# A change to a kernel

A Trainium2 kernel in Tile. Each change is traced through the code before it is run; then its result is given, and at the end why.

## The inputs

From the reference program:

~~~python
D_MODEL = 1024
BATCH = 1
SEQ = 256
DEPTH = 2
HEAD_DIM = 64
A_WIDTH = D_MODEL // 2
A_HEADS = A_WIDTH // HEAD_DIM
DILATED_BRANCHES = ((128, 1), (512, 4), (2048, 16))
BLOCK = 128
B_WIDTH = D_MODEL // 2
B_GROUPS = 4
B_GROUP_CH = B_WIDTH // B_GROUPS
CHUNK = 128
C_WIDTH = D_MODEL // 2
CONV_WIDTH = 31
D_WIDTH = D_MODEL // 2
D_HEADS = D_WIDTH // HEAD_DIM
N_BUCKETS = 32
MAX_DISTANCE = 2048
N_GROUPS = 4
EXPERTS_PER_GROUP = 4
N_EXPERTS = N_GROUPS * EXPERTS_PER_GROUP
EXPERT_TOP_K = 2
D_EXPERT = D_MODEL // 2
EPS = 1e-6
NEG = -1e30
N_EVEN = (DEPTH + 1) // 2
N_ODD = DEPTH // 2
DEPTH_2 = 1
GRID_W = 64
D_A = D_MODEL
A_BLOCKS = 16
A_BW = D_A // A_BLOCKS
CONV_W = 4
RG_C = 8.0
N_HEADS = 16
D_B = N_HEADS * HEAD_DIM
WIN_R = 8
WIN_C = 16
IN_SPLITS = (D_A, D_A, D_B, D_B, D_B, D_B, D_MODEL, D_MODEL)
IN_COLS = sum(IN_SPLITS)
_drawn_inputs = setup_inputs
def setup_inputs(seed=0):
    out = dict(first_inputs(seed))
    for name, value in second_inputs(seed + 1).items():
        if name != "x":
            out[name + "_2"] = value
    return out
def setup_inputs(seed=0):
    import zlib
    import numpy as np
    out = dict(_drawn_inputs(seed))
    spreads = {}
    factors = {'ev_gmlp_ln_g': 3.842,
     'ev_gmlp_ln_b': 8.0,
     'ev_b_s': 2.827,
     'od_b_dw': 7.937,
     'od_conv_ln_g': 2.678,
     'od_conv_ln_b': 8.0,
     'moe_b_group': 8.0,
     'moe_b_router': 8.0,
     'g_pre_2': 3.391,
     'b_r_f_2': 50.764,
     'b_i_f_2': 29.635,
     'b_r_b_2': 59.419,
     'b_i_b_2': 29.833,
     'rpb_2': 8.0,
     'g_final_2': 8.53,
     'conv_b_2': 4.234}
    for name, (base, spread) in spreads.items():
        noise = np.random.default_rng([zlib.crc32(name.encode()), seed]).standard_normal(out[name].shape)
        drawn = base * np.exp(spread * noise) if base else spread * noise
        out[name] = __import__('jax').numpy.asarray(drawn.astype(out[name].dtype))
    for name, factor in factors.items():
        out[name] = (out[name] * factor).astype(out[name].dtype)
    return out
~~~

## The kernel

This version passes the check below. Parts that the changes do not touch are left out, as marked.

~~~python
import math
from contextlib import ExitStack
import numpy as np
import concourse.bass as bass
import concourse.tile as tile
from concourse import mybir
from concourse._compat import with_exitstack
F32 = mybir.dt.float32
F32R = mybir.dt.float32r
BF = mybir.dt.bfloat16
I32 = mybir.dt.int32
AF = mybir.ActivationFunctionType
OP = mybir.AluOpType
AX = mybir.AxisListType
THREE = {mybir.EngineType.PE, mybir.EngineType.DVE, mybir.EngineType.Activation}
PSUM = bass.MemoryType.PSUM
P = 128
D = 1024
NT = 256
KD = D // P
EPS = 1e-6
NEG = -1e30
RING = 12
RING2 = 4
RINGM = 4
RINGX = 1
LAST = 11
# ... lines 28 to 32 left out
TAPS = 5
TAPS2 = 6
TAPSV = 4
LRU = 2
FB = 2
FC = 2
FD = 1
WARM1 = 0
GA = {2: (0, 4), 3: (4, 8), **{e: (2 * (e % 4), 2 * (e % 4) + 2) for e in range(4, 12)}}
PAIR = [("b2_z", t) for t in range(4, 8)]
W = (0, 0, 8, 0, 0, 0, 0)
QKA = (0, 1, 2, 3)
SQD = ((1, 1),)
TRB = "BD"
WARM2 = 0
F1 = 2
PIN = 7
# ... lines 50 to 52 left out
WL = 3
F2 = 0
DVS = (0, 2, 2, 2, 2, 2, 2, 2, 2, 2, 2, 2, 2, 2, 2, 2)
def _t5_bucket(dist):
    d = np.maximum(dist, 1).astype(np.float32)
    large = 16 + (np.log(d / 16) / np.log(2048 / 16) * 16).astype(np.int32)
    return np.where(dist < 16, dist, np.minimum(large, 31)).astype(np.int32)
def _ada(w, first=range(8)):
    n = w.shape[1] // 256
    order = [*first, *range(12, 20), *range(8, 12), *range(20, 24)] if n == 24 else range(n)
    return w.reshape(KD, P, n, 256).transpose(2, 1, 0, 3)[list(order)]
def _ws(w):
    k, n = w.shape[0] // P, w.shape[1] // 256
    return w.reshape(k, P, n, 2, P).transpose(2, 1, 3, 0, 4)
def _ts(w):
    n = w.shape[1] // 512
    return w.reshape(2, 4, P, n, 512).transpose(3, 0, 2, 1, 4).reshape(2 * n, P, 4, 512)
def _col(v):
    return v.reshape(-1, P).T
COLS = {}
# ... lines 73 to 80 left out
NCOLS = _at
def _layout(i):
    A = {}
# ... lines 84 to 144 left out
def model(ctx: ExitStack, tc: tile.TileContext, A, out, stop=None):
    nc = tc.nc
    V, S, T, G = nc.vector, nc.scalar, nc.tensor, nc.gpsimd
    cst = ctx.enter_context(tc.tile_pool(name="cst", bufs=1, reuse_waits="tile"))
    ringp = ctx.enter_context(tc.tile_pool(name="ring", bufs=RING2, reuse_waits="tile"))
    ps = ctx.enter_context(tc.tile_pool(name="ps", bufs=2, space=PSUM, reuse_waits="tile"))
    def bank(tag, name, shape=(P, 512), dt=F32):
        return ps.tile(list(shape), dt, name=name, tag=tag)
    plan, tiles = [], {}
    state = {"half": 0, "loaded": 0, "taken": 0, "freed": 0, "small": 0, "rings": ([], [], [], [])}
    pools = {}
    def flat(ap):
        return ap.rearrange("p a b -> p (a b)") if len(ap.shape) == 3 else (
            ap.rearrange("p a b c -> p (a b c)") if len(ap.shape) == 4 else ap)
    def rings(j):
        if j >= state["small"]:
            return [1]
        open_ = [g for g, n in ((2, "ringm"), (3, "ringx")) if any(a <= j < a + 96 for a in state["moe"]) and n in pools]
        return open_ + ([0] if j >= state["small"] - LAST else [0, 1])
    def load():
        while state["loaded"] < len(plan):
# ... lines 166 to 172 left out
            w = (ringb, ringp, pools.get("ringm"), pools.get("ringx"))[g].tile([P, 2048], F32, name="ring", tag="ring")
# ... lines 174 to 176 left out
    def take(*what):
        assert plan[state["taken"]][0] == what, (plan[state["taken"]][0], what)
        w = tiles.pop(state["taken"])
        state["taken"] += 1
        return w
    def free(n=1):
        state["freed"] += n
        load()
    def moe_plan(l):
        return [((f"moe{l}", e, t), A[f"moe{l}"][e, t]) for e in range(16) for t in range(6)]
    def some(n, a, b):
        return [((n, t), A[n][t]) for t in range(a, b)]
    L0 = [("ev_q", 0, 1, 1), ("ev_q", 1, 1, 1), ("ev_v", 0, 2, 2), ("ev_q", 2, 1, 1), ("ev_q", 3, 1, 1), ("ev_q", 4, 1, 1), ("ev_q", 5, 1, 1), ("ev_v", 2, 2, 2)]
    L1 = [("od_q", t, 1, n) for t, n in ((0, 1), (1, 1), (2, 1), (4, 1), (5, 0), (6, 1), (7, 1))] + [("od_v", 0, 2, 0), ("od_q", 3, 1, 0)]
    def mixed(parts, name, ahead=0):
        out, t = some(name, 8, 8 + ahead), 8 + ahead
        for n, a, step, fills in parts:
            out += some(n, a, a + step) + some(name, t, t + fills)
            t += fills
        return out + some(name, t, 24)
# ... lines 197 to 208 left out
    cols = cst.tile([P, NCOLS], F32, name="cols")
    nc.sync.dma_start(cols, A["cols"])
    def col(n, k=None):
        a, w = COLS[n]
        return cols[:, a:a + w] if k is None else cols[:, a + k:a + k + 1]
    x = [cst.tile([P, D], F32, name=f"x{t}") for t in range(2)]
    for t in range(2):
        nc.sync.dma_start(x[t], A["x"][t * P:(t + 1) * P])
    jp = cst.tile([P, P], F32, name="jp")
    G.iota(jp, pattern=[[1, P]], base=0, channel_multiplier=-1, allow_small_or_imprecise_dtypes=True)
    ident = cst.tile([P, P], F32, name="ident")
    V.tensor_scalar(ident, jp, 0.0, None, op0=OP.is_equal)
    eps = cst.tile([P, 1], F32, name="eps")
    V.memset(eps, EPS)
    ssq = cst.tile([P, 2, 2], F32, name="ssq")
    ssq2 = cst.tile([P, 2, 2], F32, name="ssq2")
    identr = cst.tile([P, P], F32R, name="identr")
    V.tensor_copy(identr, ident)
    identb = cst.tile([P, P], BF, name="identb")
    V.tensor_copy(identb, ident)
    tri = cst.tile([P, P], BF, name="tri")
    V.tensor_scalar(tri, jp, 0.0, None, op0=OP.is_gt)
    onesb = cst.tile([P, P], BF, name="onesb")
    V.memset(onesb, 1.0)
    iota64 = cst.tile([P, 64], F32, name="iota64")
    G.iota(iota64, pattern=[[1, 64]], base=1, channel_multiplier=0, allow_small_or_imprecise_dtypes=True)
    slot = cst.tile([P, 1], F32, name="slot")
    for h in range(2):
        G.iota(slot[64 * h:64 * h + 64], pattern=[[0, 1]], base=1, channel_multiplier=1, allow_small_or_imprecise_dtypes=True)
    w4 = cst.tile([P, 4], F32, name="w4")
    G.iota(w4, pattern=[[-1, 4]], base=4, channel_multiplier=0, allow_small_or_imprecise_dtypes=True)
    par = cst.tile([P, 2, 4], F32, name="par")
# ... lines 241 to 244 left out
    rbias = cst.tile([P, 2, 20], F32, name="rbias")
    sc_ = cst.tile([P, 16], F32, name="silu_c")
# ... lines 247 to 249 left out
    zc = cst.tile([P, KD, 39], F32, name="zc")
    V.memset(zc, 0.0)
    def use_c(ci):
        V.tensor_copy(zc[:, :, 7], sc_[:, 8 * ci:8 * ci + 8])
    use_c(0)
    sel8 = cst.tile([P, 8], F32, name="sel8")
    V.tensor_reduce(sel8, ident.rearrange("p (j n) -> p n j", j=4)[:, 0:8], axis=AX.X, op=OP.add)
    lam = cst.tile([P, 16], F32, name="lam")
    sn = cst.tile([P, 16], F32, name="sn")
    sp_ = cst.tile([P, 16], F32, name="sp_")
    sn2 = cst.tile([P, 16], F32, name="sn2")
    le = cst.tile([P, 16], F32, name="le")
# ... lines 262 to 278 left out
    def bcast(dst, src, by=G):
        n = dst.shape[0]
        by.dma_start(dst, bass.AP(tensor=src.tensor, offset=src.offset, ap=[[0, n], [1, src.shape[-1]]]))
    wk = ctx.enter_context(tc.tile_pool(name="wk", bufs=2, reuse_waits="tile"))
    adap = ctx.enter_context(tc.tile_pool(name="ada", bufs=1, reuse_waits="tile"))
    big = ExitStack()
    ctx.enter_context(big)
    ringb = big.enter_context(tc.tile_pool(name="ringb", bufs=RING - RING2, reuse_waits="tile"))
    load()
    fill = {"gen": iter(()), "tag": "A", "hook": lambda: None}
    def ada_rows(p, w, r, start=True, stop=True):
        for k in range(KD):
            j = k % 4
            T.matmul(p[32 * j:32 * j + 32, :256], zc[:, k, 7 - r:39 - r], w[:, k], start=start and k < 4, stop=stop and k >= 4,
                     skip_group_check=True)
    def ada(name, t0, cols, ends=()):
        tile_of = lambda t: take(name, t0 + t).rearrange("p (k n) -> p k n", k=KD)
        for n, done in cols:
            p = bank(fill["tag"][0], "ada")
            for t in range(n):
                ada_rows(p, tile_of(t), t, t == 0, t == n - 1)
                if t == n - 1:
                    e = adap.tile([P, 256], F32, name="e", tag="e")
# ... lines 302 to 311 left out
        for t, end in enumerate(ends):
# ... lines 313 to 316 left out
            e = adap.tile([P, 256], F32, name="e", tag="e")
# ... lines 318 to 325 left out
        def part(a, b, k):
            def done(p):
                n = a.shape[1]
                at = slice(k, k + n)
                V.tensor_tensor(pairs(b), p[:, 0:n // 2], pairs(col(bsh)[:, at]), op=OP.add)
                V.tensor_tensor(pairs(a), p[:, n // 2:n], pairs(col(bsc)[:, at]), op=OP.add)
                V.scalar_tensor_tensor(a, a, 1.0, col(g)[:, at], op0=OP.add, op1=OP.mult)
            return n_tiles(a), done
# ... lines 334 to 337 left out
    def ada_row(row):
        def to_row(t):
            def end(p, e):
                cs = slice(256 * t, 256 * t + 256)
                T.matmul(p, sel8[:, 0:1].to_broadcast([P, P]), e, start=True, stop=True)
                V.tensor_tensor(row[:, cs], p, row[:, cs], op=OP.add)
            return end
        return [to_row(t) for t in range(4)]
    def ada_dup(row):
        def to_row(t):
            def end(p, e):
                r, cs = slice(64 * (t // 2), 64 * (t // 2) + 64), slice(256 * (t % 2), 256 * (t % 2) + 256)
                T.matmul(p[r], sel8[:, 0:1].to_broadcast([P, 64]), e, start=True, stop=True)
                V.tensor_tensor(row[r, cs], p[r], row[r, cs], op=OP.add)
            return end
        return [to_row(t) for t in range(4)]
    def spread(row, c):
        for h in range(2):
            p = bank("A", "row")
            for k in range(4):
                T.matmul(p[:, k * P:k * P + P], c[:, 4 * h + k:4 * h + k + 1].to_broadcast([P, P]), ident, start=True, stop=True)
            S.activation(row[:, h * 512:h * 512 + 512], p, AF.Copy)
    def fill_with(name, t0, tag, cols, ends=()):
        fill["gen"], fill["tag"] = ada(name, t0, cols, ends), tag
    def some_fill(n=99):
        for _ in range(n):
            if next(fill["gen"], 1):
                break
    mod = {}
    for n in ("a1_0", "b1_0"):
        mod[n] = tuple(cst.tile([P, 4], F32, name=f"{n}_{h}") for h in range(2))
    for n in ("a2_0", "b2_0", "a1_1", "b1_1", "a2_1", "b2_1", "a_2", "b_2"):
        mod[n] = cst.tile([P, 8], F32, name=n)
    g1row = cst.tile([P, D], F32, name="g1row")
    g2dup = cst.tile([P, 512], F32, name="g2dup")
    lk = lambda: pools["lk"]
    def split(w):
        h = pools["hl"].tile([P, 1024], F32R, name="wh", tag="wh")
        if fill.get("dve") and (fill["dve"] > 1 or state["half"] % 2):
            V.tensor_copy(h, w)
        else:
            S.activation(h, w, AF.Copy)
        state["half"] += 1
        l = pools["hl"].tile([P, 1024], F32R, name="wl", tag="wl", bufs=WL)
        V.tensor_tensor(l, w, h.bitcast(F32), op=OP.subtract)
        return h, l
    def proj_ws(what, xh, xl, evac, yh=None, yl=None):
# ... lines 385 to 387 left out
        for c in range(2):
            if c and yh is not None:
                xh, xl = yh, yl
            h, l = parts[c]
# ... lines 392 to 399 left out
    def half_ts(name, t, p, kk, xh, xl, after=None):
        w = take(name, t)
        def products(q, ts):
            h, l = parts[q]
            for c in range(2):
                k = 4 * kk + 2 * q + c
                hk, lk = h[:, c * 512:c * 512 + 512], l[:, c * 512:c * 512 + 512]
                for t in ts:
                    n = slice(t * P, t * P + P)
                    T.matmul(p[t], xh[:, k, n], hk, start=k == 0, stop=False)
                    T.matmul(p[t], xl[:, k, n], hk, start=False, stop=False)
                    T.matmul(p[t], xh[:, k, n], lk, start=False, stop=k == KD - 1)
        parts = []
        for q in range(2):
            parts.append(split(w[:, q * 1024:q * 1024 + 1024]))
            fill["hook"]()
            if after is None:
                products(q, (0, 1))
        if after is not None:
            for t in range(2):
                for q in range(2):
# ... lines 421 to 423 left out
    def proj_ts(name, t0, xh, xl, evac):
        p = [bank("A", "pt0"), bank("A", "pt1")]
        for kk in range(2):
            half_ts(name, t0 + kk, p, kk, xh, xl)
        for t in range(2):
            evac(t, p[t])
    def rsqrt(dst, v, up=0):
        n = v.shape[1]
        i = wk.tile([P, n], I32, name="ri")
        t = wk.tile([P, n], F32, name="rt")
        vs = wk.tile([P, 3, n], F32, name="rv")
        s0 = up - 3
        V.tensor_scalar(i, v.bitcast(I32), 1, None, op0=OP.arith_shift_right)
        V.tensor_scalar(vs[:, 0], v, 4.0 ** -s0, None, op0=OP.mult)
# ... lines 438 to 447 left out
    def square(t, hh, to=None, src=None):
        j = wk.tile([P, 512], F32, name="junk", tag="junk", bufs=1)
        src = x[t][:, hh * 512:hh * 512 + 512] if src is None else src
        return S.activation(j, src, AF.Square, accum_out=(ssq if to is None else to)[:, t, hh:hh + 1])
    def norm_scale():
        ss = wk.tile([P, 2], F32, name="ss")
        rs = wk.tile([P, 2], F32, name="rs")
        V.scalar_tensor_tensor(ss, ssq[:, :, 0], D * EPS, ssq[:, :, 1], op0=OP.add, op1=OP.add)
        rsqrt(rs, ss, 5)
        return rs
    def to_hT(src, rs, a, b, xh, xl, on_act=(), between=None):
        at = lambda v, k: v[k // 4][:, k % 4:k % 4 + 1] if isinstance(v, tuple) else v[:, k:k + 1]
        dg = lk().tile([P, 2, P], F32, name="dg", bufs=1)
        for t in range(2):
            first = V.tensor_scalar(dg[:, t], ident, rs[:, t:t + 1], None, op0=OP.mult)
        if between:
            between()
        fs = {}
        def low(k):
            V.tensor_tensor(xl[:, k], fs[k], xh[:, k].bitcast(F32), op=OP.subtract)
        for k in range(KD):
# ... lines 469 to 474 left out
            fs[k] = lk().tile([P, NT], F32, name="hf")
# ... lines 476 to 484 left out
    def out_proj(name, oh, ol, between=None, midway=lambda: None):
        def ev(hh, t, p):
            tmp = lk().tile([P, 512], F32, name="t1", bufs=1)
            cs = slice(hh * 512, hh * 512 + 512)
            V.tensor_tensor(tmp, p, g1row[:, cs], op=OP.mult)
            V.tensor_tensor(x[t][:, cs], x[t][:, cs], tmp, op=OP.add)
            square(t, hh)
        if between is None:
            for hh in range(2):
                proj_ts(name, 2 * hh, oh, ol, lambda t, p, hh=hh: ev(hh, t, p))
                if hh == 0:
                    midway()
        else:
            p = [[bank(g, "pt0"), bank(g, "pt1")] for g in "AC"]
            between()
            for hh in range(2):
                half_ts(name, 2 * hh, p[hh], 0, oh, ol)
            for hh in range(2):
                half_ts(name, 2 * hh + 1, p[hh], 1, oh, ol)
                for t in range(2):
                    ev(hh, t, p[hh][t])
                if hh == 0:
                    midway()
    def moe_consts(l):
        a2, b2 = mod[f"a2_{l}"], mod[f"b2_{l}"]
        wr = cst.tile([P, KD, 20], F32, name="wr", tag="wr")
        lb = cst.tile([P, 20], F32, name="lb", tag="lb")
        nc.sync.dma_start(wr, A[f"rt{l}"])
        p = bank("A", "rbias")[:, :20]
        for k in range(KD):
            T.matmul(p, b2[:, k:k + 1].to_broadcast([P, P]), wr[:, k], start=k == 0, stop=k == KD - 1)
        V.tensor_tensor(lb, p, rbias[:, l], op=OP.add)
        V.tensor_tensor(wr, wr, a2[:, :, None].to_broadcast([P, KD, 20]), op=OP.mult)
        return wr, lb
# ... lines 519 to 537 left out
    def open_ring(l):
        pools["ringm"] = more_ring.enter_context(tc.tile_pool(name=f"ringm{l}", bufs=RINGM, side="right", reuse_waits="tile"))
        state["rings"][2].clear()
        load()
    def moe(l, wr, lb, pl, late):
        a2, b2 = mod[f"a2_{l}"], mod[f"b2_{l}"]
        with more_ring, tc.tile_pool(name=f"moe{l}", bufs=1, reuse_waits="tile") as mp, \
                tc.tile_pool(name=f"moew{l}", bufs=2, reuse_waits="tile") as mw, ExitStack() as order2, ExitStack() as order:
            order.enter_context(tc.manual_schedule(engines=THREE))
            if RINGX:
                pools["ringx"] = order2.enter_context(tc.tile_pool(name=f"ringx{l}", bufs=RINGX, reuse_waits="tile"))
                state["rings"][3].clear()
                load()
            sm = lambda shape, n, dt=F32: mp.tile([P] + shape, dt, name=n)
            th = mp.tile([P, 2, D], F32R, name="th")
            tl = mp.tile([P, 2, D], F32R, name="tl")
            xT = mw.tile([P, KD, NT], F32, name="xT", tag="xg")[:, 0:4]
            zerob = mw.tile([P, 512], BF, name="zerob", tag="yf", bufs=1)
            V.memset(zerob, 0.0)
            def warm(n):
                if n:
                    p = bank("A", "warm")
                    for _ in range(n):
                        T.matmul(p, zerob[:, :P], zerob, start=True, stop=True, skip_group_check=True)
# ... lines 562 to 574 left out
            def low(t):
                V.scalar_tensor_tensor(tl[:, t], x[t], rs[:, t:t + 1], th[:, t].bitcast(F32), op0=OP.mult, op1=OP.subtract)
# ... lines 577 to 592 left out
            def group():
                got["g"] = yield from top(lg[:, :, 0:4], "g")
            def experts():
                le = lg[:, :, 4:].rearrange("p t (g e) -> p t g e", g=4)
                m1, o1 = yield from top(le, "1", [4])
                e2 = sm([2, 4, 4], "e2")
                V.scalar_tensor_tensor(e2, o1, -3e38, le, op0=OP.mult, op1=OP.add)
                yield
                got["e"] = (m1, o1, *(yield from top(e2, "2", [4])))
            chains = [experts(), group()]
            while chains:
                chains = [c for c in chains if next(c, 1) is None]
            (gm, og), (m1, o1, mm2, o2) = got["g"], got["e"]
            se = sm([2, 4, 4], "se")
# ... lines 607 to 624 left out
            gw = sm([2], "gw")
            gc = sm([8], "gc")
            gates = sm([2, 16], "gates")
            def route_done():
# ... lines 629 to 647 left out
            def places(g):
                oh = mw.tile([P, 2, 4, 64], F32R, name="oh", bufs=1)
                for t in range(2):
                    V.tensor_tensor(oh[:, t], iota64[:, None, :].to_broadcast([P, 4, 64]),
                                    r[:, t, 4 * g:4 * g + 4, None].to_broadcast([P, 4, 64]), op=OP.is_equal)
                return oh
            def gather(oh, dst, ks, high_first=False):
                banks = [bank("A", "gat") for _ in range(len(ks) // 2)]
                parts = [(0, th), (0, tl), (1, th), (1, tl)]
                for ns in (((0, 1, 2), (3,)) if high_first else ((0, 1, 2, 3),)):
# ... lines 658 to 669 left out
            def slot_gates(g, oh):
                pg = bank("B", "pg")[:, :8].rearrange("p (i e) -> p i e", i=2)
                for i in range(2):
                    for t in range(2):
                        T.matmul(pg[:, i], oh[:, t, 2 * i:2 * i + 2].bitcast(F32), gates[:, t, 4 * g:4 * g + 4], start=t == 0, stop=t == 1)
                gs = mw.tile([P, 2, 4], F32, name="gs")
                V.tensor_tensor(gs, pg, par, op=OP.mult)
                V.tensor_reduce(gc[:, 2 * g:2 * g + 2], gs, axis=AX.X, op=OP.add)
            def oht_of(e, off):
                p = bank("B", "oht")[:, :256]
                for t in range(2):
                    T.matmul(p[:, t * P:t * P + P], rb[:, t, e:e + 1].to_broadcast([P, P]), identb, start=True, stop=True)
                o = mw.tile([P, NT], F32R, name="oht")
                V.tensor_scalar(o, p, off, None, op0=OP.is_equal)
                return o
            def up(e, w, xg, hh, midway=lambda: None):
                u0 = 64 * (e % 2)
                us, gs_ = slice(u0, u0 + 64), slice(64 - u0, 128 - u0)
                p = bank("A", "gu")[:, :256]
                wg = w[2 * hh].rearrange("p (k n) -> p k n", k=KD)
                wu = w[2 * hh + 1].rearrange("p (k n) -> p k n", k=KD)
                for k in range(KD):
                    T.matmul(p[gs_], xg[:, k], wg[:, k], start=k == 0, stop=k == KD - 1)
                    T.matmul(p[us], xg[:, k], wu[:, k], start=k == 0, stop=k == KD - 1)
                    if k == 3:
                        midway()
                return p
            def hidden(e, p, gate, tag=""):
                u0 = 64 * (e % 2)
                us, gs_ = slice(u0, u0 + 64), slice(64 - u0, 128 - u0)
                hs = mw.tile([P, 256], F32, name="hs", bufs=1)
                hd = mw.tile([P, 256], F32, name="hd", tag="hd" + tag, bufs=1 if tag else 2)
                S.activation(hs[us], p[gs_], AF.Silu)
                V.scalar_tensor_tensor(hd[us], hs[us], gate, p[us], op0=OP.mult, op1=OP.mult)
                return hd
            def turn(e, hd, ht, hh):
                us = slice(64 * (e % 2), 64 * (e % 2) + 64)
                pt = bank("B", "hidT")[:, :128].rearrange("p (c s) -> p c s", c=2)
                for c in range(2):
                    T.transpose(pt[:, c], hd[us, c * P:c * P + P], ident[us, us])
                V.tensor_copy(ht[:, 2 * hh:2 * hh + 2], pt)
            def down(y, w, ht, kk, cs=slice(0, 512)):
                for k in (2 * kk, 2 * kk + 1):
                    wd = w[4 + k // 2].rearrange("p (c h n) -> p c h n", c=2, h=2)
                    for h in range(2):
                        T.matmul(y[64 * h:64 * h + 64, cs], ht[:, k], wd[:, k % 2, h, cs], start=k == 0 and cs.start == 0, stop=k == 3,
                                 skip_group_check=cs != slice(0, 512))
            def gated(y, into=None, cs=slice(0, 512)):
                yf, Y = into or (mw.tile([P, 512], F32, name="yf", tag="yf", bufs=1), Yx)
                V.tensor_tensor(yf[:, cs], y[:, cs], g2dup[:, cs], op=OP.mult)
                for h in range(2):
                    a, b = slice(64 * h, 64 * h + 64), slice(64 - 64 * h, 128 - 64 * h)
                    S.activation(Y[a, h, cs], yf[a, cs], AF.Copy)
                    V.tensor_tensor(Y[b, h, cs], yf[a, cs], Y[a, h, cs].bitcast(F32), op=OP.subtract)
                return yf, Y
            def scatter(o, Y, cs=slice(0, 512)):
                for h in range(2):
                    for t in range(2):
                        T.matmul(z[t][h][:, cs], o[:, t * P:t * P + P], Y[:, h, cs], start=False, stop=True, skip_group_check=True)
            halves = (slice(0, 256), slice(256, 512))
            def finish(y, w, ht, o):
                into = None
                for cs in halves:
                    down(y, w, ht, 1, cs)
                    into = gated(y, into, cs)
                for cs in halves:
                    scatter(o, into[1], cs)
            def more_tokens(e, w, b, nv):
                if b < 3:
                    tc.mark_branch_hint_location(f"more{l}_{e}_{b + 1}", hint=nv > b, engines=[mybir.EngineType.PE])
                us = slice(64 * (e % 2), 64 * (e % 2) + 64)
                oe = mp.tile([P, 2, 2, 64], F32R, name="oe")
                re = mp.tile([P, 2], F32, name="re")
                V.tensor_scalar(re, r[:, :, e], -64.0 * b, None, op0=OP.add)
                for t in range(2):
                    V.tensor_tensor(oe[:, t], iota64[:, None, :].to_broadcast([P, 2, 64]),
                                    re[:, t:t + 1, None].to_broadcast([P, 2, 64]), op=OP.is_equal)
                off = mp.tile([P, 1], F32, name="off")
                V.tensor_scalar(off, slot, 64.0 * b, None, op0=OP.add)
                xe = mw.tile([P, KD, 64], F32, name="xe", tag="yf", bufs=1)
                for k4 in range(2):
                    pe = bank("A", "gat")
                    for k in range(4 * k4, 4 * k4 + 4):
                        ks, c0 = slice(k * P, k * P + P), P * (k % 4)
                        n = 0
                        for t in range(2):
                            for src in (th, tl):
                                T.matmul(pe[:, c0:c0 + P], src[:, t, ks], oe[:, t], start=n == 0, stop=n == 3)
                                n += 1
                    for k in range(4 * k4, 4 * k4 + 4):
                        c0 = P * (k % 4)
                        if k % 2:
                            S.activation(xe[:, k], pe[:, c0:c0 + 64], AF.Identity, scale=a2[:, k:k + 1], bias=b2[:, k:k + 1])
                        else:
                            V.tensor_scalar(xe[:, k], pe[:, c0:c0 + 64], a2[:, k:k + 1], b2[:, k:k + 1], op0=OP.mult, op1=OP.add)
                o = oht_of(e, off)
                pq = bank("B", "pq")[:, :1]
                for t in range(2):
                    T.matmul(pq, oe[:, t].bitcast(F32), gates[:, t, e:e + 1], start=t == 0, stop=t == 1)
                ge1 = mp.tile([P, 1], F32, name="ge1")
                V.tensor_copy(ge1, pq)
                ht = mw.tile([P, 4, 64], F32, name="ht")
                p0 = up(e, w, xe, 0)
                hd0 = hidden(e, p0, ge1[us], "x")
                p1 = up(e, w, xe, 1, lambda: turn(e, hd0, ht, 0))
                hd1 = hidden(e, p1, ge1[us], "x")
                y = bank("B", "y")
                for cs in halves:
                    down(y, w, ht, 0, cs)
                turn(e, hd1, ht, 1)
                finish(y, w, ht, o)
            def more(e, w, nv):
                def block(b):
                    with tc.If(nv > b - 1, label=f"more{l}_{e}" + (f"_{b}" if b > 1 else "")):
                        with tc.manual_schedule(engines=THREE):
                            more_tokens(e, w, b, nv)
                        if b < 3:
                            block(b + 1)
                block(1)
            def half(e, w, xg, hh, between=None):
                u0 = 64 * (e % 2)
                p = up(e, w, xg[:, :, 64 * (e % 4):64 * (e % 4) + 64], hh)
                free(2)
                if between:
                    between()
                return hidden(e, p, gc[u0:u0 + 64, e // 2:e // 2 + 1])
            xg = mw.tile([P, KD, 256], F32, name="xg", tag="xg")
            oh = places(0)
            xb = sm([16], "xb")
            V.tensor_scalar(xb, pr[:, 2], 64.0, None, op0=OP.is_gt)
            for c in (128.0, 192.0):
# ... lines 801 to 804 left out
            for k in (0, 4):
                gather(oh, xg, range(k, k + 4), True)
                some_fill(99 if k else FD)
                warm(W[5 + k // 4])
            route_done()
            nv = nc.values_load(xi[0:1, 0:1], min_val=0, max_val=3)
            tc.mark_branch_hint_location(f"more{l}_0", hint=nv > 0, engines=[mybir.EngineType.PE])
            w = [take(f"moe{l}", 0, t) for t in range(6)]
            hd0 = half(0, w, xg, 0, lambda: slot_gates(0, oh))
            z = [[bank("C", "z"), bank("C", "z")], [bank("D", "z"), bank("D", "z")]]
            for t in range(2):
                for h in range(2):
                    T.matmul(z[t][h], zerob[:, :P], zerob, start=True, stop=True, skip_group_check=True)
                    src = x[t][:, h * 512:h * 512 + 512]
                    if h:
                        S.activation(z[t][h], src, AF.Copy)
                    else:
                        V.tensor_copy(z[t][h], src)
            order.close()
            Yx = cst.tile([P, 2, 512], F32R, name="Y", tag="x0")
            for e in range(16):
                more(e, w, nv)
                with ExitStack() as part:
                    if e == 15:
                        if l == 1:
                            fg = x[1]
                            junk2 = mp.tile([P, 512], F32, name="junk2", tag="tl")
                        tail.enter_context(tc.manual_schedule(engines=THREE))
                    else:
                        part.enter_context(tc.manual_schedule(engines={mybir.EngineType.PE}))
                    ht = mw.tile([P, 4, 64], F32, name="ht")
                    turn(e, hd0, ht, 0)
                    if e < 15:
                        nv = nc.values_load(xi[0:1, e + 1:e + 2], min_val=0, max_val=3)
                        tc.mark_branch_hint_location(f"more{l}_{e + 1}", hint=nv > 0, engines=[mybir.EngineType.PE])
                    o = oht_of(e, slot)
                    if e == 15:
                        if l == 1:
                            spread(fg, col("fin"))
                    hd1 = half(e, w, xg, 1)
                    y = bank("B", "y")
                    for cs in halves if e == 15 else (slice(0, 512),):
                        down(y, w, ht, 0, cs)
                    turn(e, hd1, ht, 1)
                    if e in GA:
                        ks = GA[e]
                        if ks[0] == 0:
                            oh = places(e // 4 + 1)
                            xn = mw.tile([P, KD, 256], F32, name="xg", tag="xg")
                        for k in range(*ks, 2):
                            gather(oh, xn, range(k, k + 2))
                    if e == 15:
                        finish(y, w, ht, o)
                        free(2)
                        x[0] = cst.tile([P, D], F32, name="x0")
# ... lines 860 to 875 left out
                        break
                    down(y, w, ht, 1)
                    free(2)
                    Y = gated(y)[1]
                    w = [take(f"moe{l}", e + 1, t) for t in range(6)]
                    if e % 4 == 3:
                        xg = xn
                        slot_gates(e // 4 + 1, oh)
                    hd0 = half(e + 1, w, xg, 0)
                    scatter(o, Y)
        pools.pop("ringm")
        pools.pop("ringx", None)
        return sq
    tail = ExitStack()
    def behind(done):
        st = ExitStack()
        for i in done:
            st.enter_context(tc.issue_after(i.ins))
        return st
    early = ExitStack()
    a0 = early.enter_context(tc.tile_pool(name="a0", bufs=1, side="right", reuse_waits="tile"))
    with tc.tile_pool(name="act0", bufs=1, reuse_waits="tile") as pools["act"], \
            tc.tile_pool(name="lk0", bufs=2, reuse_waits="tile") as pools["lk"], tc.tile_pool(name="hl0", bufs=HL0, reuse_waits="tile") as pools["hl"]:
        bcast(g1row, A["drows"][0], nc.sync)
        relb = a0.tile([P, 8, 256], F32, name="relb")
        nc.sync.dma_start(relb, A["relb"])
        wst = a0.tile([P, 4, P], F32, name="wst")
        nc.sync.dma_start(wst, A["wst"])
        rows = a0.tile([P, 1536], F32, name="rows")
# ... lines 905 to 915 left out
        xh = pools["act"].tile([P, KD, NT], F32R, name="xh", tag="xh")
        xl = pools["act"].tile([P, KD, NT], F32R, name="xl", tag="xl")
        to_hT(x, rs, mod["a1_0"], mod["b1_0"], xh, xl, HT0)
        dl = lk().tile([P, 256], F32, name="dl", tag="sb")
        G.iota(dl, pattern=[[-1, 256]], base=128, channel_multiplier=1, allow_small_or_imprecise_dtypes=True)
        cnt = lk().tile([P, 256], F32, name="cntb", tag="pb")
        V.tensor_scalar(cnt, dl, 128.0, None, op0=OP.is_le)
        for st in (4, 16):
            mi = lk().tile([P, 256], I32, name="mi", tag="t1", bufs=1)
            V.tensor_copy(mi, dl)
            V.tensor_scalar(mi, mi, st - 1, None, op0=OP.bitwise_and)
            mf = lk().tile([P, 256], F32, name="mf", tag="hf")
            V.tensor_copy(mf, mi)
            V.scalar_tensor_tensor(cnt, mf, 0.0, cnt, op0=OP.is_equal, op1=OP.add)
        ge = lk().tile([P, 256], F32, name="ge", tag="hf")
# ... lines 931 to 933 left out
        lc = lk().tile([P, 256], F32, name="lc", tag="sg")
# ... lines 935 to 941 left out
        qT = a0.tile([P, 4, NT], F32, name="qT")
        kT = a0.tile([P, 4, NT], F32, name="kT")
        uT = a0.tile([P, 4, NT], F32, name="uT")
        vg = a0.tile([P, 2, 2, 512], F32, name="vg")
# ... lines 946 to 952 left out
            def ev(c, p, i=i):
                j = 2 * i + c
                if j < 4:
                    V.tensor_scalar(qT[:, j], p, 0.125, None, op0=OP.mult)
                else:
                    V.tensor_copy(kT[:, j - 4], p)
# ... lines 959 to 963 left out
        oh = pools["act"].tile([P, KD, NT], F32R, name="xh", tag="xh")
        ol = pools["act"].tile([P, KD, NT], F32R, name="xl", tag="xl")
        st6 = a0.tile([P, 2, 6], F32, name="st6")
        mv = a0.tile([P, 2, 2], F32, name="mv")
        lrs = a0.tile([P, 2], F32, name="lrs")
# ... lines 969 to 973 left out
        for t in range(2):
# ... lines 975 to 980 left out
            t1 = lk().tile([P, 4, P], F32, name="t1", bufs=1)
# ... lines 982 to 985 left out
        for hp in range(4):
# ... lines 987 to 993 left out
            for p, (h, r) in zip(sc, two):
                sb = lk().tile([P, 384], F32, name="sb")
                mx = wk.tile([P, 4], F32, name="mx")
# ... lines 997 to 999 left out
                dn = wk.tile([P, 2], F32, name="dn")
# ... lines 1001 to 1008 left out
                pb = lk().tile([P, 384], F32, name="pb")
# ... lines 1010 to 1023 left out
        with tc.tile_pool(name="lx0", bufs=1, reuse_waits="tile") as lx:
            xT = lx.tile([P, 4, NT], F32, name="xT")
            out_proj("ev_o", oh, ol, midway=lambda: logits(pl, xT, rt[0], 0))
    if stop == "xa0":
        for t in range(2):
# ... lines 1029 to 1036 left out
    e1 = early.enter_context(tc.tile_pool(name="e1", bufs=1, side="right", reuse_waits="tile"))
    with tc.tile_pool(name="a1", bufs=1, reuse_waits="tile") as a1, tc.tile_pool(name="act1", bufs=1, reuse_waits="tile") as pools["act"], \
            tc.tile_pool(name="lk1", bufs=2, reuse_waits="tile") as pools["lk"], tc.tile_pool(name="hl1", bufs=HL1, reuse_waits="tile") as pools["hl"]:
# ... lines 1040 to 1044 left out
        xh = pools["act"].tile([P, KD, NT], F32R, name="xh", tag="xh")
        xl = pools["act"].tile([P, KD, NT], F32R, name="xl", tag="xl")
        done = (sq, *to_hT(x, rs, mod["a1_1"], mod["b1_1"], xh, xl, HT1, lambda: some_fill(AH1)))
        tail.close()
        negtri = e1.tile([P, P], F32, name="negtri")
        V.tensor_scalar(negtri, jp, 0.0, -1.0, op0=OP.is_le, op1=OP.mult)
        negone = e1.tile([P, P], F32, name="negone")
        V.memset(negone, -1.0)
        meanw = a1.tile([P, P], F32, name="meanw")
        V.memset(meanw, 1.0 / 512)
        msk = e1.tile([P, 2, P], F32R, name="msk")
        for c in range(2):
            V.tensor_scalar(msk[:, c], jp, 0.0, NEG, op0=OP.is_le, op1=OP.mult)
        wdw = a1.tile([P, 124], F32, name="wdw")
        V.tensor_scalar(wdw, col("wdw"), 0.5, None, op0=OP.mult)
        glu = e1.tile([P, 4, 30 + NT], F32, name="glu")
        V.memset(glu[:, :, 0:30], 0.0)
        cv = a1.tile([P, 4, NT], F32, name="cv")
        qT = e1.tile([P, 4, NT], F32, name="qT")
        kT = e1.tile([P, 4, NT], F32, name="kT")
        taps = [(c, j) for c in range(4) for j in range(31)]
        ready = set()
        def some_taps(n):
            while n and taps and taps[0][0] in ready:
                c, j = taps.pop(0)
                n -= 1
                w = wdw[:, c * 31 + j:c * 31 + j + 1]
                if j == 0:
                    V.tensor_scalar(cv[:, c], glu[:, c, 0:NT], w, col("bdw", c), op0=OP.mult, op1=OP.add)
                else:
                    V.scalar_tensor_tensor(cv[:, c], glu[:, c, j:j + NT], w, cv[:, c], op0=OP.mult, op1=OP.add)
        def od_proj(i, fills, n=TAPS):
            hold = {}
            def ev(c, p):
                some_taps(n)
                if i < 4:
                    if c == 0:
                        hold["s"] = lk().tile([P, NT], F32, name="sg")
# ... lines 1083 to 1094 left out
        v = e1.tile([P, 2, 512], F32, name="v")
# ... lines 1096 to 1104 left out
        oh = pools["act"].tile([P, KD, NT], F32R, name="oh", tag="xh")
        ol = pools["act"].tile([P, KD, NT], F32R, name="ol", tag="xl")
        fill["tag"] = "A"
        zs, abs_, ats, pos, late = {}, {}, {}, {}, {}
        def scores(h):
            hp, r = h // 2, slice(64 * (h % 2), 64 * (h % 2) + 64)
            zz = zs[h] = bank("CD"[h % 2], "zz")
            T.matmul(zz[:, 0:128], kT[r, hp, 128:256], qT[r, hp, 128:256], start=True, stop=False, skip_group_check=True)
            T.matmul(zz[:, 128:384], kT[r, hp, 0:128], qT[r, hp, 0:256], start=False, stop=False, skip_group_check=True)
            T.matmul(zz[:, 0:256], identr, msk, start=False, stop=True, skip_group_check=True)
            ab = abs_[h] = e1.tile([P, 384], F32, name="ab", tag="ab", bufs=3)
            S.activation(ab, zz[:, :384], AF.Abs)
            S.activation(ab, ab, AF.Exp, scale=-1.0)
            S.activation(ab, ab, AF.Ln, bias=1.0)
        def soft(h):
            late[h, 0] = V.scalar_tensor_tensor(abs_[h], zs[h][:, :384], 0.0, abs_[h], op0=OP.max, op1=OP.add)
        def weights(h):
            zz, ab = zs[h], abs_[h]
            T.matmul(zz[:, 0:128], negtri, ab[:, 0:128], start=False, stop=False, skip_group_check=True)
            T.matmul(zz[:, 128:384], negtri, ab[:, 128:384], start=False, stop=False, skip_group_check=True)
            T.matmul(zz[:, 256:384], negone, ab[:, 0:128], start=False, stop=True, skip_group_check=True)
            at = ats[h] = e1.tile([P, 384], F32, name="pb", tag="pb", bufs=2)
            late[h, 1] = S.activation(at, zz[:, :384], AF.Exp)
        def values(h):
            hp, r, at = h // 2, slice(64 * (h % 2), 64 * (h % 2) + 64), ats[h]
            if h % 2 == 0:
                pos[hp] = bank("B", "po")[:, :256]
            po = pos[hp]
            T.matmul(po[r], v[:, 0, h * 64:h * 64 + 64], at[:, 128:384], start=True, stop=False)
            T.matmul(po[r, 128:256], v[:, 1, h * 64:h * 64 + 64], at[:, 0:128], start=False, stop=True)
            if h % 2:
                S.activation(oh[:, hp], po, AF.Copy)
                V.tensor_tensor(ol[:, hp], po, oh[:, hp].bitcast(F32), op=OP.subtract)
# ... lines 1138 to 1158 left out
        def norm_conv():
# ... lines 1160 to 1165 left out
            for c in range(4):
                sq = lk().tile([P, NT], F32, name="hf")
                S.activation(sq, cv[:, c], AF.Square)
                T.matmul(pv, meanw, sq, start=c == 0, stop=c == 3)
            rs = lk().tile([P, NT], F32, name="sg")
# ... lines 1171 to 1180 left out
        xT = a1.tile([P, 4, NT], F32, name="xT", tag="cv")
# ... lines 1182 to 1194 left out
    with tc.tile_pool(name="b2", bufs=1, reuse_waits="tile") as b2, tc.tile_pool(name="act2", bufs=2, reuse_waits="tile") as pools["act"], tc.tile_pool(name="lk2", bufs=2, reuse_waits="tile") as pools["lk"], \
            tc.tile_pool(name="hl2", bufs=HL2, reuse_waits="tile") as pools["hl"], tc.tile_pool(name="b2w", bufs=2, reuse_waits="tile") as bw:
        grow = g1row
        bcast(grow, A["drows"][2])
        ss = wk.tile([P, 2], F32, name="ss")
        s2 = wk.tile([P, 2], F32, name="s2")
        r2 = wk.tile([P, 2], F32, name="r2")
# ... lines 1202 to 1206 left out
        xh = pools["act"].tile([P, KD, NT], F32R, name="xh", tag="xh")
        xl = pools["act"].tile([P, KD, NT], F32R, name="xl", tag="xl")
        done = (sq, *to_hT(x, r2, mod["a_2"], mod["b_2"], xh, xl, HT2, lambda: some_fill(B2F)))
        tail.close()
        rs = wk.tile([P, 2], F32, name="rs")
# ... lines 1212 to 1215 left out
        xc = b2.tile([P, KD, NT], F32, name="xc", tag="xc")
        ys = b2.tile([P, KD, NT], F32, name="ys")
        xs = b2.tile([P, KD, NT], F32, name="xs", tag="zb")
        qT = b2.tile([P, KD, NT], F32, name="qT")
        kT = b2.tile([P, KD, NT], F32, name="kT")
        def lru():
            for q in range(2):
                R = b2.tile([P, 4, 2, NT], F32, name="lr", tag="lr")
                I = b2.tile([P, 4, 2, NT], F32, name="li", tag="li")
                a = b2.tile([P, 4, 2, NT], F32, name="la", tag="la")
                for j in range(4):
                    c = 4 * q + j
                    lw = bw.tile([P, 4, 64], F32, name="lw")
# ... lines 1229 to 1241 left out
                for j in range(4):
                    w = bw.tile([P, 2, NT], F32, name="w")
# ... lines 1244 to 1261 left out
        def some_lru(n=99):
            for _ in range(n):
                if next(steps, 1):
                    break
# ... lines 1266 to 1287 left out
        def tanh1(p):
            f = lk().tile([P, NT], F32, name="sg")
            S.activation(f, p, AF.Tanh, scale=0.5)
            return f
        zb = b2.tile([P, KD, NT], F32, name="zb", tag="zb")
# ... lines 1293 to 1299 left out
        yh = pools["act"].tile([P, KD, NT], F32R, name="xh", tag="xh")
        yl = pools["act"].tile([P, KD, NT], F32R, name="xl", tag="xl")
        for i in range(4):
            def ev(c, p, i=i):
                j = 2 * i + c
                f = lk().tile([P, NT], F32, name="hf")
                V.scalar_tensor_tensor(f, tanh1(p), 1.0, p, op0=OP.add, op1=OP.mult)
                V.scalar_tensor_tensor(f, f, 0.5, ys[:, j], op0=OP.mult, op1=OP.mult)
                S.activation(yh[:, j], f, AF.Copy)
                V.tensor_tensor(yl[:, j], f, yh[:, j].bitcast(F32), op=OP.subtract)
            proj_ws(("b2_z", 4 + i), xh, xl, ev)
        v = b2.tile([P, 2, D], F32, name="v", tag="la")
        for hh in range(2):
            proj_ts("b2_v", 2 * hh, xh, xl, lambda t, p, hh=hh: V.tensor_copy(v[:, t, hh * 512:hh * 512 + 512], p))
        mg = b2.tile([P, KD, NT], F32, name="mg", tag="xc")
        ah = b2.tile([P, KD, NT], F32R, name="ah", tag="lr")
        al = b2.tile([P, KD, NT], F32R, name="al", tag="li")
        probs = {}
        def attend(hp):
            nb = bw.tile([P, 2, 384], F32, name="nb")
# ... lines 1320 to 1325 left out
            for s, sc in enumerate(scs):
                sb = lk().tile([P, 2, 256], F32, name="sb", tag="sb", bufs=4)
                mx = wk.tile([P, 4], F32, name="mx")
                dn = wk.tile([P, 2], F32, name="dn")
# ... lines 1330 to 1338 left out
        def values(hp):
            po = bank("D", "po")[:, :256]
            pbs = []
            for s in range(2):
# ... lines 1343 to 1347 left out
                pb = lk().tile([P, 2, 256], F32, name="pb", tag="pb")
# ... lines 1349 to 1354 left out
            f = lk().tile([P, NT], F32, name="hf")
# ... lines 1356 to 1361 left out
            def ev(c, p, i=i, hold=hold):
                if c == 0:
                    hold["s"] = tanh1(p)
                else:
                    V.scalar_tensor_tensor(mg[:, i], hold["s"], 1.0, p, op0=OP.add, op1=OP.mult)
# ... lines 1367 to 1370 left out
        for i in range(8):
            hold = {}
            def ev(c, p, i=i, hold=hold):
                if c == 0:
                    hold["s"] = tanh1(p)
                else:
                    f = lk().tile([P, NT], F32, name="hf")
                    V.scalar_tensor_tensor(f, hold["s"], 1.0, p, op0=OP.add, op1=OP.mult)
                    V.tensor_tensor(mg[:, i], mg[:, i], f, op=OP.add)
            proj_ws(("b2_z", 16 + i), xh, xl, ev, ah, al)
        oh = pools["act"].tile([P, KD, NT], F32R, name="xh", tag="xh")
        ol = pools["act"].tile([P, KD, NT], F32R, name="xl", tag="xl")
# ... lines 1383 to 1385 left out
        fg = b2.tile([P, D], F32, name="fg2", tag="qT")
        bcast(fg, A["drows"][4])
        y = b2.tile([P, 2, D], F32, name="y", tag="kT")
        rs = wk.tile([P, 2], F32, name="rs")
        ss = wk.tile([P, 2], F32, name="ss")
        def residual(hh, t, p):
            tmp = lk().tile([P, 512], F32, name="t1", bufs=1)
            cs = slice(hh * 512, hh * 512 + 512)
            V.tensor_tensor(tmp, p, grow[:, cs], op=OP.mult)
            V.tensor_tensor(x[t][:, cs], x[t][:, cs], tmp, op=OP.add)
            square(t, hh)
            V.tensor_tensor(y[:, t, cs], x[t][:, cs], fg[:, cs], op=OP.mult)
        proj_ts("b2_o", 0, oh, ol, lambda t, p: residual(0, t, p))
        p = [bank("A", "pt0"), bank("A", "pt1")]
        half_ts("b2_o", 2, p, 0, oh, ol)
        def finish(t):
            residual(1, t, p[t])
            V.scalar_tensor_tensor(ss[:, t:t + 1], ssq[:, t, 0:1], D * EPS, ssq[:, t, 1:2], op0=OP.add, op1=OP.add)
            rsqrt(rs[:, t:t + 1], ss[:, t:t + 1], 5)
            S.activation(y[:, t, 0:512], y[:, t, 0:512], AF.Copy, scale=rs[:, t:t + 1])
            S.dma_start(out[t * P:(t + 1) * P, 0:512], y[:, t, 0:512])
            V.tensor_scalar(y[:, t, 512:], y[:, t, 512:], rs[:, t:t + 1], None, op0=OP.mult)
            nc.sync.dma_start(out[t * P:(t + 1) * P, 512:], y[:, t, 512:])
        half_ts("b2_o", 3, p, 1, oh, ol, finish)
def _build(ins):
    import concourse.bacc as bacc
    nc = bacc.Bacc("TRN2", target_bir_lowering=False, num_devices=1)
    A = {n: nc.dram_tensor(n, a.shape, mybir.dt.from_np(a.dtype), kind="ExternalInput").ap() for n, a in ins.items()}
    out = nc.dram_tensor("out", (NT, D), F32, kind="ExternalOutput").ap()
    with tile.TileContext(nc) as tc:
        model(tc, A, out)
    return nc
def kernel(**inputs):
    from concourse.bass_utils import run_bass_kernel_spmd
    ins = _layout(inputs)
    nc = _build(ins)
    r = run_bass_kernel_spmd(nc, [ins], core_ids=[0])
    return r.results[0]["out"].reshape(1, NT, D)
~~~

## The check

Each version is built for the chip and then run in the instruction-level simulator with its race detector on. The run must end, and the outputs must be finite and agree with the reference within bounds. A version can fail by a data race, a semaphore race, a deadlock, NaN or inf, wrong values, a read of memory that it has not written, or a refusal by the build. The simulator fills memory that was never written with NaN and refuses most reads of bytes that still belong to an earlier tile. Tile gives a tile its slot at its first write; tiles of one tag take their slots in the order in which the code first writes them, while other ready work may be reordered; a deadlock over slots is found when the kernel is built.

## Change 1, to the kernel above

~~~diff
--- before.py
+++ after.py
@@ -682,10 +682,10 @@
                 o = mw.tile([P, NT], F32R, name="oht")
                 V.tensor_scalar(o, p, off, None, op0=OP.is_equal)
                 return o
-            def up(e, w, xg, hh, midway=lambda: None):
+            def up(e, w, xg, hh, midway=lambda: None, p=None):
                 u0 = 64 * (e % 2)
                 us, gs_ = slice(u0, u0 + 64), slice(64 - u0, 128 - u0)
-                p = bank("A", "gu")[:, :256]
+                p = bank("A", "gu")[:, :256] if p is None else p
                 wg = w[2 * hh].rearrange("p (k n) -> p k n", k=KD)
                 wu = w[2 * hh + 1].rearrange("p (k n) -> p k n", k=KD)
                 for k in range(KD):
@@ -747,8 +747,8 @@
                 off = mp.tile([P, 1], F32, name="off")
                 V.tensor_scalar(off, slot, 64.0 * b, None, op0=OP.add)
                 xe = mw.tile([P, KD, 64], F32, name="xe", tag="yf", bufs=1)
+                pe = bank("A", "gat")
                 for k4 in range(2):
-                    pe = bank("A", "gat")
                     for k in range(4 * k4, 4 * k4 + 4):
                         ks, c0 = slice(k * P, k * P + P), P * (k % 4)
                         n = 0
@@ -769,9 +769,9 @@
                 ge1 = mp.tile([P, 1], F32, name="ge1")
                 V.tensor_copy(ge1, pq)
                 ht = mw.tile([P, 4, 64], F32, name="ht")
-                p0 = up(e, w, xe, 0)
+                p0 = up(e, w, xe, 0, p=pe[:, :256])
                 hd0 = hidden(e, p0, ge1[us], "x")
-                p1 = up(e, w, xe, 1, lambda: turn(e, hd0, ht, 0))
+                p1 = up(e, w, xe, 1, lambda: turn(e, hd0, ht, 0), pe[:, 256:])
                 hd1 = hidden(e, p1, ge1[us], "x")
                 y = bank("B", "y")
                 for cs in halves:
@@ -786,13 +786,11 @@
                         if b < 3:
                             block(b + 1)
                 block(1)
-            def half(e, w, xg, hh, between=None):
+            def half(e, w, xg, hh):
                 u0 = 64 * (e % 2)
                 p = up(e, w, xg[:, :, 64 * (e % 4):64 * (e % 4) + 64], hh)
                 free(2)
-                if between:
-                    between()
-                return hidden(e, p, gc[u0:u0 + 64, e // 2:e // 2 + 1])
+                return hidden(e, p, gc[u0:u0 + 64, e // 2:e // 2 + 1]) if hh else p
             xg = mw.tile([P, KD, 256], F32, name="xg", tag="xg")
             oh = places(0)
             xb = sm([16], "xb")
@@ -810,7 +808,6 @@
             nv = nc.values_load(xi[0:1, 0:1], min_val=0, max_val=3)
             tc.mark_branch_hint_location(f"more{l}_0", hint=nv > 0, engines=[mybir.EngineType.PE])
             w = [take(f"moe{l}", 0, t) for t in range(6)]
-            hd0 = half(0, w, xg, 0, lambda: slot_gates(0, oh))
             z = [[bank("C", "z"), bank("C", "z")], [bank("D", "z"), bank("D", "z")]]
             for t in range(2):
                 for h in range(2):
@@ -820,10 +817,13 @@
                         S.activation(z[t][h], src, AF.Copy)
                     else:
                         V.tensor_copy(z[t][h], src)
+            p0 = half(0, w, xg, 0)
+            slot_gates(0, oh)
             order.close()
             Yx = cst.tile([P, 2, 512], F32R, name="Y", tag="x0")
             for e in range(16):
                 more(e, w, nv)
+                hd0 = hidden(e, p0, gc[64 * (e % 2):64 * (e % 2) + 64, e // 2:e // 2 + 1])
                 with ExitStack() as part:
                     if e == 15:
                         if l == 1:
@@ -881,7 +881,7 @@
                     if e % 4 == 3:
                         xg = xn
                         slot_gates(e // 4 + 1, oh)
-                    hd0 = half(e + 1, w, xg, 0)
+                    p0 = half(e + 1, w, xg, 0)
                     scatter(o, Y)
         pools.pop("ringm")
         pools.pop("ringx", None)
~~~

### Trace

1. The hunks, in order.
   - `up` gains `p=None` and takes a new tag A bank only when none is given.
   - `more_tokens`: `pe = bank("A", "gat")` moves out of the `k4` loop, so there is one bank instead of two.
   - `more_tokens`: both `up` calls write `pe[:, :256]` and `pe[:, 256:]` instead of two new tag A banks.
   - `half` loses `between`; for `hh == 0` it returns the PSUM view `p`, for `hh == 1` the SBUF tile from `hidden`.
   - The early `hd0 = half(0, ...)` goes. The z setup (tags C and D) now comes before `p0 = half(0, w, xg, 0)` and `slot_gates(0, oh)` (tag B), all still before `order.close()`.
   - `hidden(e, p0, ...)` now stands after `more(e, w, nv)`, touching `hs`, `hd`, `gc` and the tag A bank.
   - The loop end now has `p0 = half(e + 1, w, xg, 0)` where it had `hd0`.

2. `up` and its operands. The new argument is keyword in the first call and sixth positional in the second, after the lambda, which matches the signature. `pe` is [128, 512] fp32, one 2 KiB bank; each half is [128, 256]. `p[gs_]` and `p[us]` are then [64, 256], as with `bank("A", "gu")[:, :256]`. The second view starts 1024 bytes into the bank and ends at 2048, so no matmul crosses a bank.

3. Is the single `pe` safe over two trips of `k4`? Trip 0 writes columns 0, 128, 256 and 384, four matmuls each with `start=n == 0, stop=n == 3`. ACT and DVE evacuate `pe[:, c0:c0 + 64]` into `xe[:, 0..3]`. Trip 1 then overwrites the same columns on PE. Formerly a second slot separated them; now a write after read lies inside one tile. Tile records that dependency, so the first matmul of trip 1 waits for the evacuations. In the values, `start` clears bits over the bank, and each four-matmul group closes before the next opens. Trip 1 therefore overwrites at n = 0 and adds for n = 1..3. This costs time only.

4. Next, `up(e, w, xe, 0, p=pe[:, :256])`. Its matmuls write the bank of `pe` that both evacuations read, so they follow both by the same-bank order within one tile. The `gs_` and `us` groups interleave over k, but lie on partitions 0-63 and 64-127: disjoint quadrants. The Trainium skill's page on PSUM makes the zero region bank × written quadrants, so neither start clears the other's bits. All 256 columns are overwritten at k = 0, so stale gather data does not enter.

5. Does `up(..., 1, ..., pe[:, 256:])` destroy p0 before `hidden` reads it? Its starts clear bits over the same bank and quadrants, but not data, and the first group has stopped at k = 7. The columns are disjoint. The engine conflict remains: `hidden(e, p0, ...)` reads `p[gs_]` on ACT and `p[us]` on DVE in the bank PE writes next. The views belong to one tile, and Tile serializes same-bank accesses of two engines within a tensor, so up-1's first matmul waits for those reads. The ACT and DVE reads are also ordered through `hs[us]`, which DVE consumes.

6. Can that wait form a cycle with `midway`? At k == 3, PE runs `turn(e, hd0, ht, 0)`, which needs `hd0`. `hd0` depends on up-0 and ge1 only, both earlier in PE order. Up-1's first matmul merely needs the same reads that lead to `hd0`. No engine in the chain waits for later PE work. Closed by the order `p0 = up`, `hd0 = hidden`, `p1 = up`.

7. Tag A slots, two in all. For e = 0: p0 takes one and lives through `more(0)`. The block for b = 1 takes the other as `pe`; its last read is in `hd1 = hidden(e, p1, ...)`, before the nested `block(2)`. Then b = 2 and b = 3 can each reuse that slot. With the old four allocations per block, reuse was also needed. Would strict rotation give b = 2 the slot of p0, whose reader stands after the If? Tile allocates from the slots that are free, so the released one serves. After the If, `hidden` frees p0 and `half(e, w, xg, 1)` takes a slot.

8. A middle trip, e = 6. `half(6, w, xg, 1)` is read by `hidden` inside `half`. GA[6] = (4, 6) yields one gather bank, evacuated into `xn`; the gather body is partly left out. Then p0(7) takes a slot. At the If for e = 7 the older tenants have readers earlier in program order, so one slot comes free for `pe`. For e = 15, `hidden` precedes the two `spread` banks, and the loop breaks before making another p0.

9. The moved `hidden` and its SBUF tags. `hs` has one buffer. The block's `hs` tiles are written first in code order, then the outer one, and each is consumed at once by the `hd` write. `hd` with two buffers holds hd0(e) and hd1(e); the block uses the separate tag "hdx". Nothing in the block reads the outer `hd0`, because its own is a local. No buffer is held waiting for a later one.

10. The gate column. For e = 0, `slot_gates(0, oh)` writes `gc[:, 0:2]` after `half` and before the loop; `hidden` reads `gc[0:64, 0:1]`. For e = 4, `slot_gates(1, oh)` wrote columns 2 and 3 in trip 3, before `half(4, ...)`. For e = 15, column 7 came from group 3 in trip 11. `up` does not read `gc`, so removing `between` loses no order.

11. The moved z setup. Its `zerob` (tag "yf") is memset long before, and its last z read now comes earlier; the next tenants of "yf" come later. PE runs four zero matmuls, and ACT and DVE then copy `x` over them. None needs p0, so no cycle arises under `manual_schedule`. The bits are set by the matmuls with start, so the later scatter, with `start=False`, adds onto the seeded x. C and D have no user between the old and new positions. `Yx`, on tag "x0", still follows the reads of x.

12. The weights. `free(2)` still follows `up` for both halves, and `more(e, w, nv)` rereads the same `w` before the later half as it did, so ring accounting is unchanged: six takes and three `free(2)` per expert. The lines of `load` are partly left out; nothing in its call order moves relative to `take`.

13. No fault was found. The riskiest new access is up-1 writing the bank that `hidden` has just read, closed by same-bank ordering within `pe`; next is p0 held across the nested Ifs, closed by `pe`'s last read before `block(b + 1)` and allocation from free slots. The remaining doubt is slot handling inside nested conditional blocks. The forecast is that the version ends and agrees with the reference.

Verdict before the run: it passes the check (chance of passing: 86 in 100).

### Result

The version deadlocked.

~~~text
DeadlockException: Deadlock detected!
Tile oh_4751 (needed by I-4752, InstTensorTensor from kernel.py::651) is waiting for a slot of tag 'oh' (without tag= or offset=, a tile's tag is its name) of pool 'moew0' (bufs=1); all of that tag's slots are held by oh_3581.
Tile gat_1964 (needed by I-1950, BassTileConditionalBlock from kernel.py::783) is waiting for a slot of tag 'A' of pool 'ps' (bufs=2); only 1 of that tag's slots is held (by gu_1919), but this control-flow block can't start until as many are free as its body uses.
Tile ring_1936 (needed by I-1937, InstDMACopy from kernel.py::174) is waiting for a slot of tag 'ring' (without tag= or offset=, a tile's tag is its name) of pool 'ringm0' (bufs=4); all of that tag's slots are held by ring_1412, ring_1414, ring_1416, ring_1418.
Tile ring_2471 (needed by I-2472, InstDMACopy from kernel.py::174) is waiting for a slot of tag 'ring' (without tag= or offset=, a tile's tag is its name) of pool 'ring' (bufs=4); all of that tag's slots are held by ring_1458, ring_1492, ring_1831, ring_1865.
Tile ring_2498 (needed by I-2499, InstDMACopy from kernel.py::174) is waiting for a slot of tag 'ring' (without tag= or offset=, a tile's tag is its name) of pool 'ringb' (bufs=8); all of that tag's slots are held by ring_1558, ring_1592, ring_1635, ring_1645, ring_1712, ring_1722, ring_1770, ring_1780.
Tile ring_3007 (needed by I-3008, InstDMACopy from kernel.py::174) is waiting for a slot of tag 'ring' (without tag= or offset=, a tile's tag is its name) of pool 'ringx0' (bufs=1); all of that tag's slots are held by ring_1619.
If the tiles on a line above must be live at the same time, raise bufs= for their tag or give some of them another tag.
  line 1421, in kernel: nc = _build(ins)
  line 1415, in _build: with tile.TileContext(nc) as tc:
~~~

## Trying a fix

The tag A line says that the block opened in `more` cannot start: of two slots, `gu_1919` holds one, and the block needs both free. `gu_1919` is `p0`, whose reader `hidden` the change moved behind `more(e, w, nv)`; it is freed only after the block. The body takes tag A at `pe = bank("A", "gat")`, once per nested `b`, three tiles in all; the refusal implies that the entry count for them is two, although each dies before the next. Step 7 assumed reuse of one free slot. The `oh` and ring lines likely follow from the stalled experts. A repair must remove tag A from the conditional body. C and D hold `z`; B is empty at the If and already used inside, so `pe` belongs there.

~~~diff
--- before.py
+++ after.py
@@ -748,5 +748,5 @@
                 V.tensor_scalar(off, slot, 64.0 * b, None, op0=OP.add)
                 xe = mw.tile([P, KD, 64], F32, name="xe", tag="yf", bufs=1)
-                pe = bank("A", "gat")
+                pe = bank("B", "gat")
                 for k4 in range(2):
                     for k in range(4 * k4, 4 * k4 + 4):
~~~

The body then uses no tag A slot, so `p0` may stay live across it. In tag B, `pe` holds one slot while `oht`, `pq`, the first `hidT` and `y` pass through the other in turn; the second `hidT` takes the slot of `pe` after `hidden` has read `p1`. The peak is two and PSUM stays at eight banks. The risk is this tight sequence in the nested blocks, or a fault that the deadlock hid. Chance of passing: 86 in 100.

The patched version passed the check.

The run shows that the block can start beside `p0` once its body takes no tag A bank, and that `pe` fits in tag B with `oht`, `pq`, `hidT` and `y`; the patched version was not run on a chip. It does not show the entry count for tag A. The patch cures the fault for the check. Taking tag A out of the body is one repair, not the only one as "must" says: calling `hidden` ahead of `more` again would free the slot too, but would undo that part of the change. The patch gives up one thing: `pe` leaves one tag B slot to those banks until `hidden` has read `p1`.

## Why change 1 failed

The rule comes from the message: a conditional block whose tiles of a tag are all made inside it, as here in tag A, waits at its entry for as many free slots of that tag as its body uses. The outermost If contains the `pe` of all three levels, because `block(b + 1)` stands inside `tc.If`. The message prints no figure for the count. It cannot exceed the tag's slots: before the change the three levels made twelve tag A tiles on two banks, and the block could start.

Before the change, `half` called `hidden` ahead of `more`, so no `gu` tile crossed the If and both tag A banks could be free at entry.

On a chip. The build stops while the instructions are being ordered, so no program exists and nothing reaches a chip.

The trace in hindsight. Step 7 went wrong: "Then b = 2 and b = 3 can each reuse that slot", closed with "Tile allocates from the slots that are free, so the released one serves." It assumed that a slot released inside the body counts when the If starts. It also drew comfort from the old four allocations per block, although both banks could be free then.

Step 8 repeats the error with "so one slot comes free for `pe`", and step 13 closes its second risk the same way, though it names the right place as the remaining doubt.

The printed code showed the parts: each level makes its own `pe`, tag A has two banks, and `p0` is read only after `more`. Tile schedules an If's contents as one discrete unit, which should have prompted a count of the whole nest before entry. The reservation rule is stated only by the message, which prints no figure for the count.

Steps 3, 5 and 6, on the single `pe` and the two halves of its bank, hold and bear on the repair.

To carry over. When a change keeps a pool tile live across a Tile `If` that does not use it and whose reader comes after it, and the body's tiles of that tag are all made inside it, count the tag's tiles over the whole body, nested Ifs included and up to the tag's `bufs` at most, against the slots still free at entry. If that count is larger than the free slots, do not rely on reuse within the body to let the block start.
